# A change to a kernel

A Trainium2 kernel in Tile. Each change is traced through the code before it is run; then its result is given, and at the end why.

## The inputs

From the reference program:

~~~python
D_MODEL = 2048
BATCH = 1
SEQ = 256
DEPTH = 2
HEAD_DIM = 128
GRID_W = 64
BLOCK = 128
EPS = 1e-6
NEG_INF = -1e30
NA_HEADS = 8
NA_WIN_R = 8
NA_WIN_C = 16
GQ_HEADS = 8
GKV_HEADS = 2
ROPE_BASE = 10000.0
DIL_GROUPS = ((128, 1), (512, 4), (2048, 16))
DIL_HEADS_PER_GROUP = 4
DIL_HEADS = 12
ALIBI_MAX_EXP = 8.0
WA = NA_HEADS * HEAD_DIM
WB_Q = GQ_HEADS * HEAD_DIM
WB_KV = GKV_HEADS * HEAD_DIM
WC = DIL_HEADS * HEAD_DIM
WC_OUT = DIL_HEADS_PER_GROUP * HEAD_DIM
SPLIT_SIZES = (WA, WA, WA, WB_Q, WB_KV, WB_KV, WC, WC, WC, WA, WB_Q, WC_OUT, 3 * D_MODEL)
N_IN = WA * 4 + WB_Q * 2 + WB_KV * 2 + WC * 3 + WC_OUT + 3 * D_MODEL
kernel_name = "hybrid_gated_parallel_encoder"
_drawn_inputs = setup_inputs
def setup_inputs(seed: int = 0) -> dict:
    key = jax.random.key(seed)
    ks = jax.random.split(key, 12)
    f32 = jnp.float32
    return {
        "x": jax.random.normal(ks[0], (BATCH, SEQ, D_MODEL), f32),
        "pre_norm_g": 1.0 + 0.02 * jax.random.normal(ks[1], (DEPTH, D_MODEL), f32),
        "w_in": jax.random.normal(ks[2], (DEPTH, D_MODEL, N_IN), f32) * D_MODEL ** -0.5,
        "b_gate": 0.1 * jax.random.normal(ks[3], (DEPTH, 3 * D_MODEL), f32),
        "q_norm_g": 1.0 + 0.02 * jax.random.normal(ks[4], (DEPTH, HEAD_DIM), f32),
        "k_norm_g": 1.0 + 0.02 * jax.random.normal(ks[5], (DEPTH, HEAD_DIM), f32),
        "rpb": 0.1 * jax.random.normal(ks[6], (DEPTH, NA_HEADS, 2 * NA_WIN_R - 1, 2 * NA_WIN_C - 1), f32),
        "w_branch_a": jax.random.normal(ks[7], (DEPTH, WA, D_MODEL), f32) * WA ** -0.5,
        "w_branch_b": jax.random.normal(ks[8], (DEPTH, WB_Q, D_MODEL), f32) * WB_Q ** -0.5,
        "w_branch_c": jax.random.normal(ks[9], (DEPTH, WC_OUT, D_MODEL), f32) * WC_OUT ** -0.5,
        "w_out": jax.random.normal(ks[10], (DEPTH, D_MODEL, D_MODEL), f32) * D_MODEL ** -0.5,
        "post_norm_g": 1.0 + 0.02 * jax.random.normal(ks[11], (DEPTH, D_MODEL), f32),
    }
def setup_inputs(seed=0):
    import zlib
    import numpy as np
    out = dict(_drawn_inputs(seed))
    spreads = {}
    factors = {'q_norm_g': 8.0, 'k_norm_g': 8.0}
    for name, (base, spread) in spreads.items():
        noise = np.random.default_rng([zlib.crc32(name.encode()), seed]).standard_normal(out[name].shape)
        drawn = base * np.exp(spread * noise) if base else spread * noise
        out[name] = __import__('jax').numpy.asarray(drawn.astype(out[name].dtype))
    for name, factor in factors.items():
        out[name] = (out[name] * factor).astype(out[name].dtype)
    return out
~~~

## The kernel

This version passes the check below.

~~~python
from collections import deque
from contextlib import ExitStack
import numpy as np
import concourse.bass as bass
import concourse.tile as tile
from concourse import mybir
from concourse._compat import with_exitstack
F32 = mybir.dt.float32
FR = mybir.dt.float32r
BF16 = mybir.dt.bfloat16
I32 = mybir.dt.int32
AF = mybir.ActivationFunctionType
ALU = mybir.AluOpType
AX = mybir.AxisListType
PSUM = bass.MemoryType.PSUM
DEPTH, SEQ, DM, HD = 2, 256, 2048, 128
P = 128
GRID_W = 64
EPS = 1e-6
SCALE = HD ** -0.5
NEG = -1e30
WARM = 10
N_U = 47
LA_RAW, LA_HI, LA_LO = 6, 3, 2
LAG = 6
LA_UNIT, NEAR = 5, 4
UNITS = 2
class Blk:
    def __init__(self, w, nk, stat, evac, pre=None):
        self.w, self.nk, self.stat, self.evac, self.pre = w, nk, stat, evac, pre
        self.nc = nk // 2
        self.lag = False
        self.far = False
        self.twin = None
        self.twinned = False
        self.before = {}
        self.after = {}
    def pair(self, other):
        self.twin, other.twinned = other, True
    def at(self, when, key, f):
        getattr(self, when).setdefault(key, []).append(f)
class Unit:
    far = False
    def __init__(self, one, two, kc):
        self.one, self.two, self.kc = one, two, kc
        self.h, self.lo = {}, {}
@with_exitstack
def trunk(ctx, tc, x, xT, wpack, wbr_a, wbr_b, wbr_c, wout, pre_g, qk_g, bgate, post_g, abias,
          ident_d, rope_d, dist_d, x1, out):
    nc = tc.nc
    const = ctx.enter_context(tc.tile_pool(name="const", bufs=1))
    up = ctx.enter_context(tc.tile_pool(name="up", bufs=N_U))
    work = ctx.enter_context(tc.tile_pool(name="work", bufs=2))
    small = ctx.enter_context(tc.tile_pool(name="small", bufs=4))
    mm = ctx.enter_context(tc.tile_pool(name="mm", bufs=6, space=PSUM))
    aux = ctx.enter_context(tc.tile_pool(name="aux", bufs=1, space=PSUM))
    ctx.enter_context(tc.manual_schedule())
    def U(name, shape, dt=F32):
        return up.tile([P] + shape, dt, name=name, tag="u")
    def f32(ap):
        return ap.bitcast(F32)
    def pair(name, shape):
        return U(name + "h", shape, FR), U(name + "l", shape, FR)
    X = {}
    def load_x(l, nb):
        src = x if l == 0 else x1
        t = U("x", [2, 512])
        nc.sync.dma_start(out=t, in_=src[:, :, nb * 512:(nb + 1) * 512].rearrange("t p n -> p t n"))
        X[nb] = t
    gpre = const.tile([P, DEPTH * 16], F32, name="gpre")
    ident = const.tile([P, P], F32, name="ident")
    rope_c = const.tile([P, 2, 2, P], F32, name="rope_c")
    mhalf = const.tile([P, 8], F32, name="mhalf")
    nc.gpsimd.memset(mhalf, -0.5)
    nc.scalar.activation(mhalf[:, 0:1], mhalf[:, 0:1], AF.Copy)
    warm = U("warm", [2, 512], BF16)
    nc.vector.memset(warm, 0.0)
    wps = mm.tile([P, 512], F32, name="acc")
    for _ in range(WARM):
        nc.tensor.matmul(wps, lhsT=warm[:, 0, 0:P], rhs=warm[:, 1], start=True, stop=True)
    evq, light, heavy, active = deque(), deque(), deque(), []
    flow = dict(turn=0, tp=0, cool=0, hold=True, slot=0, split=9)
    def later(g, wait=0):
        light.append((flow["slot"] + wait, g))
    def step(g):
        return next(g, "end") != "end"
    def slot():
        n = 2
        flow["slot"] += 1
        while evq and n and not flow["hold"]:
            if not step(evq[0]):
                evq.popleft()
            n -= 1
        for g in list(active):
            if not step(g):
                active.remove(g)
        if light and light[0][0] < flow["slot"]:
            g = light.popleft()[1]
            if step(g):
                active.append(g)
        elif heavy and not light and not flow["cool"]:
            cool, g = heavy.popleft()
            flow["cool"] = cool
            if step(g):
                active.append(g)
        flow["cool"] = max(0, flow["cool"] - 1)
    def rsqrt(v, n):
        y = small.tile([P, n], F32, name="rs_y")
        nc.gpsimd.tensor_tensor(out=y, in0=v, in1=mhalf[:, :n], op=ALU.pow)
        return y
    def split(src, h, lo, scale=1.0):
        nc.scalar.activation(h, src, AF.Copy, scale=scale)
        if isinstance(scale, float) and scale == 1.0:
            nc.vector.tensor_tensor(out=lo, in0=src, in1=f32(h), op=ALU.subtract)
        else:
            nc.vector.scalar_tensor_tensor(lo, src, scale, f32(h), op0=ALU.mult, op1=ALU.subtract)
    def four_T(src):
        flow["tp"] += 1
        tp = aux.tile([P, 4, P], F32, name="tp", tag=("sc", "o")[flow["tp"] % 2])
        for j in range(4):
            nc.tensor.transpose(tp[:, j, :], src(j), ident)
        return tp
    def turn(srcs, n, tx):
        tt = U("tt", [4, 2, n * 32])
        for T in range(2):
            nc.vector.transpose(out=tt[:, :, T].rearrange("p j (h a) -> p h j a", h=n),
                                in_=srcs[T].rearrange("p (h b j) -> p h j b", h=n, j=4))
        run = 2 * n * 32
        flow["turn"] += 1
        d = nc.dram_tensor(f"turn{flow['turn']}", (4 * P, run), F32, kind="Internal").ap()
        nc.sync.dma_start(out=d.rearrange("(p j) r -> p j r", j=4), in_=tt.rearrange("p j t r -> p j (t r)"))
        yield
        yield
        tx.append(U("tx", [4, 2, n * 32]))
        nc.sync.dma_start(out=tx[0].rearrange("p i t r -> p i (t r)"), in_=d.rearrange("(i p) r -> p i r", i=4))
        yield
        yield
    def turned(tx, T, n):
        return tx[:, :, T].rearrange("p i (h a) -> p h i a", h=n)
    def squares(t, T):
        return t[:, :, T * P:(T + 1) * P].rearrange("p h (i a) -> p h i a", i=4)
    def mm3(out_, lhs, rhs, first, last):
        (lh, ll), (rh, rl) = lhs, rhs
        nc.tensor.matmul(out_, lhsT=lh, rhs=rh, start=first, stop=False)
        nc.tensor.matmul(out_, lhsT=lh, rhs=rl, start=False, stop=False)
        nc.tensor.matmul(out_, lhsT=ll, rhs=rh, start=False, stop=last)
    stream = []
    st = dict(raw=0, hi=0, lo=0, done=-1)
    RAW, HI, LO = {}, {}, {}
    order, ps = [], {}
    def emit_raw(i):
        b, kc = stream[i]
        if isinstance(b, Unit):
            if kc in "AB":
                x = (b.one, b.two)[kc == "B"]
                if b.kc == 0 and x.pre:
                    x.pre()
                RAW[b, kc] = U("raw", [2, 512])
                nc.sync.dma_start(out=RAW[b, kc], in_=x.w[b.kc].rearrange("p (k n) -> p k n", k=2))
            return
        if kc == 0 and b.pre:
            b.pre()
        t = U("raw", [2, 512])
        src = b.w[kc].rearrange("p (k n) -> p k n", k=2)
        if i < 2:
            for k in range(2):
                nc.sync.dma_start(out=t[:, k], in_=src[:, k])
        else:
            nc.sync.dma_start(out=t, in_=src)
        RAW[i] = t
    def emit_hi(i, ks=(slice(0, 2),)):
        b, kc = stream[i]
        if isinstance(b, Unit):
            return unit_hi(b, kc)
        HI[i] = U("wh", [2, 512], FR)
        for k in ks:
            nc.scalar.copy(HI[i][:, k], RAW[i][:, k])
    def emit_lo(i, ks=(slice(0, 2),)):
        b, kc = stream[i]
        if isinstance(b, Unit):
            return unit_lo(b, kc)
        LO[i] = U("wl", [2, 512], FR)
        for k in ks:
            nc.vector.tensor_tensor(out=LO[i][:, k], in0=RAW[i][:, k], in1=f32(HI[i][:, k]), op=ALU.subtract)
        del RAW[i]
    def minus(out_, a, b):
        nc.vector.tensor_tensor(out=out_, in0=a, in1=b, op=ALU.subtract)
    def unit_hi(u, what):
        if what == "B":
            r1, r2 = RAW[u, "A"], RAW[u, "B"]
            ta, tb = U("ta", [2, 512]), U("tb", [2, 512])
            minus(ta[:, 0], r2[:, 0], r1[:, 0])
            minus(ta[:, 1], r2[:, 1], ta[:, 0])
            minus(tb[:, 0], r2[:, 1], r2[:, 0])
            minus(tb[:, 1], r1[:, 1], ta[:, 1])
            RAW[u, "D"] = RAW.pop((u, "B"))
            RAW[u, "B"], RAW[u, "C"] = ta, tb
        if what == "D":
            u.h["D"] = U("wh", [2, 512], FR)
            for k, v in enumerate(u.all):
                nc.scalar.copy(u.h["D"][:, k], RAW[v, "D"][:, 1])
        else:
            u.h[what] = U("wh", [2, 512], FR)
            nc.scalar.copy(u.h[what], RAW[u, what])
    def unit_lo(u, what):
        u.lo[what] = U("wl", [2, 512], FR)
        if what == "D":
            for k, v in enumerate(u.all):
                minus(u.lo["D"][:, k], RAW[v, "D"][:, 1], f32(u.h["D"][:, k]))
                del RAW[v, "D"]
        else:
            minus(u.lo[what], RAW[u, what], f32(u.h[what]))
            del RAW[u, what]
    def ahead(i):
        n = len(stream)
        b = stream[i][0]
        la, room = (8, 13) if b.far else (0, 6)
        near = any(isinstance(x[0], Unit) for x in stream[i:i + NEAR])
        if near:
            la, room = LA_UNIT, 12
        for key, la, room, f in (("raw", max(LA_RAW, la + 3), 99, emit_raw),
                                 ("hi", max(LA_HI, la + 1), room, emit_hi),
                                 ("lo", max(LA_LO, la), room - 1, emit_lo)):
            most = 9 if key == "raw" else min(flow["split"], 2) if near else flow["split"]
            while most and st[key] < min(i + 1 + la, n, st["done"] + 1 + room):
                f(st[key])
                st[key] += 1
                most -= 1
    def run_half(i, T, ps):
        b, kc = stream[i]
        first = 2 * UNITS if b.twinned and T else -1 if b.twin or b.twinned else 0
        wh, wl = HI[i], LO[i]
        c = slice(T * P, (T + 1) * P)
        for k in range(2):
            kt = kc * 2 + k
            h, lo, j = b.stat(kt)
            mm3(ps, (h[:, j, c], lo[:, j, c]), (wh[:, k], wl[:, k]), kt == first, kt == b.nk - 1)
        if T == 1:
            del HI[i], LO[i]
            st["done"] = i
    def product(ps_, units, lhs, what, k, alone):
        for n, u in enumerate(units):
            x = units[0] if what == "D" else u
            h, lo = x.h[what], x.lo[what]
            q = n if what == "D" else k
            mm3(ps_, lhs(u), (h[:, q], lo[:, q]), n == 0, alone and n == len(units) - 1)
    def two_blocks(one, two):
        units = [Unit(one, two, kc) for kc in range(UNITS)]
        head = units[0]
        head.all = units
        j = len(stream)
        for u in units:
            stream.extend([(u, "A"), (u, "B")])
        p1 = len(stream)
        stream.append((one, UNITS))
        stream.extend((u, "C") for u in units)
        d = len(stream)
        stream.append((head, "D"))
        rest = len(stream)
        stream.append((two, UNITS))
        for kc in range(UNITS + 1, one.nc):
            stream.extend([(one, kc), (two, kc)])
        bank, keep = {}, {}
        def plain(n, T):
            def f(u):
                h, lo, jj = one.stat(u.kc * 2 + n)
                c = slice(T * P, (T + 1) * P)
                return h[:, jj, c], lo[:, jj, c]
            return f
        def comb(n):
            def f(u):
                t = one.combos[u.kc]
                return t[:, 0, n], t[:, 1, n]
            return f
        def new(*names):
            for n in names:
                bank[n] = mm.tile([P, 512], F32, name="acc")
            ps.update({(blk, T): bank[n] for n, blk, T in
                       (("a", one, 0), ("d", one, 1), ("c", two, 0), ("w", two, 1)) if n in bank})
        def total(n, x, y):
            nc.vector.tensor_tensor(out=keep[n], in0=x, in1=y, op=ALU.add)
        def room():
            t = U("keep", [2, 512])
            return t[:, 0], t[:, 1]
        def s1():
            new("p1", "p5")
            product(bank["p1"], units, plain(0, 0), "A", 0, True)
            product(bank["p5"], units, comb(0), "B", 0, True)
            keep["c11"], keep["p16"] = room()
            nc.scalar.copy(keep["c11"], bank.pop("p1"))
        def s2():
            new("a")
            product(bank["a"], units, plain(1, 0), "A", 1, False)
        def s3():
            new("p6")
            product(bank["p6"], units, comb(1), "B", 1, True)
            total("p16", bank.pop("p6"), keep["c11"])
            for u in units:
                for x in "AB":
                    del u.h[x], u.lo[x]
            st["done"] = p1 - 1
        def s4():
            new("d")
            product(bank["d"], units, plain(1, 1), "C", 1, False)
            keep["c12"], keep["c21"] = room()
            total("c12", bank.pop("p5"), keep["p16"])
        def s5():
            new("p7")
            product(bank["p7"], units, comb(2), "C", 0, True)
            for u in units:
                del u.h["C"], u.lo["C"]
            st["done"] = d - 1
        def s6():
            new("c")
            product(bank["c"], units, comb(3), "D", 0, False)
            del head.h["D"], head.lo["D"]
            st["done"] = d
            total("c21", bank["p7"], keep["p16"])
            keep["c22"] = keep.pop("p16")
            total("c22", bank.pop("p7"), keep["c12"])
            new("w")
        def whole(evac, of):
            def f(T, x):
                k = keep.pop(of[T])
                nc.vector.tensor_tensor(out=x, in0=x, in1=k, op=ALU.add)
                yield from evac(T, x)
            return f
        one.evac, two.evac = whole(one.evac, ("c11", "c21")), whole(two.evac, ("c12", "c22"))
        order.extend([(p1 - 1, s1), (p1, s2), (p1, 0), (p1, s3), (d - 1, s4), (p1, 1), (d, s5), (d, s6),
                      (rest, 0), (rest + 1, 0), (rest, 1), (rest + 1, 1)])
        order.extend((i, T) for i in range(rest + 2, len(stream)) for T in range(2))
    prev = {}
    def layer(l):
        blocks = []
        HT, YT, MT, SZ = {}, {}, {}, {}
        S = {}
        QT, KT, V = {}, {}, {}
        before = dict(prev)
        def sq_step(nb, T):
            if "ss0" not in S:
                S["ss0"] = small.tile([P, 2, 4], F32, name="ss0", bufs=2)
            junk = work.tile([P, 512], F32, name="junk", bufs=1)
            nc.scalar.activation(junk, X[nb][:, T], AF.Square, accum_out=S["ss0"][:, T, nb:nb + 1])
        def stats():
            v = small.tile([P, 2], F32, name="v0")
            nc.vector.tensor_reduce(out=v, in_=S["ss0"], axis=AX.X, op=ALU.add)
            nc.vector.tensor_scalar(v, v, 1.0 / DM, EPS, op0=ALU.mult, op1=ALU.add)
            y = rsqrt(v, 2)
            r = small.tile([P, 4, 2], F32, name="rsx", bufs=2)
            nc.vector.tensor_copy(r[:, 0], y)
            nc.vector.tensor_scalar(r[:, 1], y, SCALE, None, op0=ALU.mult)
            nc.vector.tensor_scalar(r[:, 2], y, 0.5, None, op0=ALU.mult)
            nc.vector.scalar_tensor_tensor(r[:, 3], y, 1.0 / HD, y, op0=ALU.mult, op1=ALU.mult)
            for i, key in enumerate(("rs", "rss", "rsh", "rs2")):
                S[key] = [r[:, i, T:T + 1] for T in range(2)]
            S["rsh2"] = r[:, 2]
            flow["hold"] = False
        def gain(kt):
            return gpre[:, l * 16 + kt:l * 16 + kt + 1]
        def ht_x(nb, js):
            t = S["xT", nb]
            if nb not in HT:
                HT[nb] = pair("hT", [4, 256])
            for j in js:
                split(t[:, j], HT[nb][0][:, j], HT[nb][1][:, j], scale=gain(nb * 4 + j))
        def ht_psum(nb, T):
            if nb not in HT:
                HT[nb] = pair("hT", [4, 256])
            h, lo = HT[nb]
            tp = four_T(lambda j: X[nb][:, T, j * P:(j + 1) * P])
            c = slice(T * P, (T + 1) * P)
            t = work.tile([P, 4, P], F32, name="s", bufs=2)
            g = gpre[:, l * 16 + nb * 4:l * 16 + nb * 4 + 4]
            for j in range(4):
                nc.scalar.activation(t[:, j], tp[:, j], AF.Copy, scale=g[:, j:j + 1])
            split(t, h[:, :, c], lo[:, :, c])
        def stat_h(kt):
            h, lo = HT[kt // 4]
            return h, lo, kt % 4
        def stat_y(ub):
            def f(kt):
                h, lo = YT[ub[kt // 4]]
                return h, lo, kt % 4
            return f
        def stat_m(kt):
            h, lo = MT[kt // 4]
            return h, lo, kt % 4
        def combos(stat, kc):
            h, lo, j = stat(2 * kc)
            t = U("cf", [2, 512])
            a = t[:, 0].rearrange("p (k n) -> p k n", k=2)
            c = t[:, 1].rearrange("p (k n) -> p k n", k=4)
            nc.vector.tensor_tensor(out=a, in0=f32(h[:, j:j + 2]), in1=f32(lo[:, j:j + 2]), op=ALU.add)
            a11, a21, a12, a22 = (a[:, k, T * P:(T + 1) * P] for k in range(2) for T in range(2))
            nc.vector.tensor_tensor(out=c[:, 0], in0=a21, in1=a22, op=ALU.add)
            minus(c[:, 1], c[:, 0], a11)
            minus(c[:, 2], a11, a21)
            minus(c[:, 3], a12, c[:, 1])
            r = U("cs", [2, 4, P], FR)
            split(c, r[:, 0], r[:, 1])
            return r
        CH, CM = {}, {}
        def proj(nb, evac, pre=None):
            b = Blk([wpack[l, nb, kc] for kc in range(8)], 16, stat_h, evac, pre)
            b.combos = CH
            blocks.append(b)
            return b
        def tr_job(dst, tok, n=4, then=None):
            tx = []
            yield from turn([tok[:, T] for T in range(2)], n, tx)
            for T in range(2):
                src = turned(tx[0], T, n)
                v = lambda t: squares(t[:, 0:n], T)
                if isinstance(dst, tuple):
                    split(src, v(dst[0]), v(dst[1]))
                else:
                    nc.scalar.copy(v(dst), src)
            if then:
                yield
                yield
                then()
        def evac_qk(store, key, which, two):
            tok = {}
            def f(T, ps):
                if T == 0:
                    tok[0] = U("tok", [2, 512])
                    store[key] = pair("qk", [4, 256]) if two else U("qkT", [4, 256])
                nc.scalar.activation(tok[0][:, T], ps, AF.Copy, scale=S[which][T])
                if T == 1:
                    later(tr_job(store[key], tok[0]))
                yield
            return f
        def evac_v(key, two, then=None):
            def f(T, ps):
                if T == 0:
                    V[key] = pair("v", [2, 512]) if two else U("v", [2, 512])
                if two:
                    split(ps, V[key][0][:, T], V[key][1][:, T], scale=S["rs"][T])
                else:
                    nc.scalar.activation(V[key][:, T], ps, AF.Copy, scale=S["rs"][T])
                if then and T == 1:
                    then()
                yield
            return f
        def evac_z(key):
            tok = {}
            def f(T, ps):
                if T == 0:
                    tok[0] = U("tok", [2, 512])
                    SZ[key] = U("z", [4, 256])
                z = tok[0][:, T]
                nc.scalar.activation(z, ps, AF.Tanh, scale=S["rsh"][T])
                nc.vector.scalar_tensor_tensor(z, z, 1.0, ps, op0=ALU.add, op1=ALU.mult)
                if T == 1:
                    later(tr_job(SZ[key], tok[0]), 1)
                yield
            return f
        def softmax(sc, p, n, w, f=None):
            nm = small.tile([P, n], F32, name="nm")
            nc.vector.tensor_reduce(out=nm, in_=sc, axis=AX.X, op=ALU.max, negate=True)
            if f is not None:
                nc.vector.tensor_tensor(out=nm, in0=nm, in1=f, op=ALU.mult)
            sm = small.tile([P, n], F32, name="sm")
            for i in range(n):
                nc.scalar.activation(p[:, i], sc[:, i], AF.Exp, bias=nm[:, i:i + 1],
                                     scale=1.0 if f is None else f[:, i:i + 1],
                                     accum_out=sm[:, i:i + 1])
            return sm
        def norm(p, sm, n, rsh):
            r = small.tile([P, n], F32, name="rsum")
            nc.vector.reciprocal(r, sm)
            nc.vector.tensor_tensor(out=r, in0=r, in1=rsh, op=ALU.mult)
            for i in range(n):
                nc.scalar.activation(p[:, i], p[:, i], AF.Copy, scale=r[:, i:i + 1])
        def gate(zb, hh, o, last):
            y = SZ[zb][:, hh]
            nc.vector.tensor_tensor(out=y, in0=o, in1=y, op=ALU.mult)
            if last:
                YT[zb] = pair("yT", [4, 256])
                split(SZ[zb], *YT[zb])
        def head_job(zb, hh, q, k, v, bias=None, f=None):
            sc = aux.tile([P, 2, 256], F32, name="sc")
            for T in range(2):
                c = slice(T * P, (T + 1) * P)
                mm3(sc[:, T], (q[0][:, c], q[1][:, c]), k, True, True)
            sp = U("sp", [2, 2, 256])
            s, p = sc, sp[:, 1]
            if bias is not None:
                s = sp[:, 0]
                nc.vector.tensor_tensor(out=s, in0=sc, in1=bias, op=ALU.add)
            sm = softmax(s, p, 2, 256, f=f)
            yield
            norm(p, sm, 2, S["rsh2"])
            yield
            yield
            tx = []
            yield from turn([p[:, T] for T in range(2)], 2, tx)
            pp = U("pp", [2, 2, 256], FR)
            ph, pl = pp[:, 0], pp[:, 1]
            for T in range(2):
                split(turned(tx[0], T, 2), squares(ph, T), squares(pl, T))
            yield
            yield
            o = aux.tile([P, 256], F32, name="o")
            for kk in range(2):
                mm3(o, v(kk), (ph[:, kk], pl[:, kk]), kk == 0, kk == 1)
            gate(zb, hh, o, hh == 3)
        def cols(pr, *ix):
            return pr[0][ix], pr[1][ix]
        ALL = slice(None)
        def job_a(u, hh, bias):
            q, k, v = QT["a", u], KT["a", u], V["a", u]
            d = slice(hh * P, (hh + 1) * P)
            return head_job(("a", u), hh, cols(q, ALL, hh), cols(k, ALL, hh),
                            lambda kk: cols(v, ALL, kk, d), bias=bias)
        def job_b(u, hh):
            d = slice(u * P, (u + 1) * P)
            return head_job(("b", u), hh, cols(QT["b", u], ALL, hh), cols(KT["b"], ALL, u),
                            lambda kk: cols(V["b"], ALL, kk, d), f=S["bf", u][:, hh])
        def job_c(hh, dist):
            q, k = [QT["c", g] for g in range(3)], [KT["c", g] for g in range(3)]
            v = [V["c", g] for g in range(3)]
            d = slice(hh * P, (hh + 1) * P)
            ps_ = []
            for T in range(2):
                c = slice(T * P, (T + 1) * P)
                sc = aux.tile([P, 1, 512], F32, name="sc")
                mm3(sc[:, 0, 0:256], cols(q[0], ALL, hh, c), cols(k[0], ALL, hh), True, True)
                for g in (1, 2):
                    nc.tensor.matmul(sc[:, 0, 128 + g * 128:256 + g * 128], lhsT=q[g][:, hh, c],
                                     rhs=k[g][:, hh, c], start=True, stop=True)
                sp = U("sp", [2, 1, 512])
                s, p = sp[:, 0], sp[:, 1]
                nc.vector.scalar_tensor_tensor(s[:, 0], dist[:, T], -(2.0 ** (-8.0 * (hh + 1) / 12)),
                                               sc[:, 0], op0=ALU.mult, op1=ALU.add)
                sm = softmax(s, p, 1, 512)
                ps_.append(p)
                yield
                norm(p, sm, 1, S["rsh"][T])
                if T == 0:
                    yield
            yield
            pp = U("pp", [2, 2, 256], FR)
            ph, pl = pp[:, 0], pp[:, 1]
            px = U("px", [2, 256])
            tx = []
            yield from turn([ps_[T][:, 0] for T in range(2)], 4, tx)
            for T in range(2):
                src = turned(tx[0], T, 4)
                split(src[:, 0:2], squares(ph, T), squares(pl, T))
                nc.scalar.copy(squares(px, T), src[:, 2:4])
            yield
            yield
            o = aux.tile([P, 256], F32, name="o")
            for kk in range(2):
                mm3(o, cols(v[0], ALL, kk, d), (ph[:, kk], pl[:, kk]), kk == 0, False)
            for T in range(2):
                c = slice(T * P, (T + 1) * P)
                for g in (1, 2):
                    nc.tensor.matmul(o[:, c], lhsT=v[g][:, T, d], rhs=px[:, g - 1, c],
                                     start=False, stop=T == 1 and g == 2)
            gate(("c", 0), hh, o, hh == 3)
        def a_unit(u):
            bias = {}
            def pre():
                for i in range(2):
                    b = U("abias", [2, 2, 256])
                    nc.sync.dma_start(out=b, in_=abias[l, u, i].rearrange("p (h t k) -> p h t k", h=2, t=2))
                    bias[i] = b
            def go():
                for hh in range(4):
                    heavy.append((3, job_a(u, hh, bias[hh // 2][:, hh % 2])))
            proj(18 + u, evac_z(("a", u)))
            proj(0 + u, evac_qk(QT, ("a", u), "rss", True))
            proj(2 + u, evac_qk(KT, ("a", u), "rs", True))
            proj(4 + u, evac_v(("a", u), True, go), pre=pre)
        def b_tables():
            gq = U("gq", [4, P])
            nc.sync.dma_start(out=gq, in_=bass.AP(tensor=qk_g.tensor, offset=qk_g.offset + l * 4 * P,
                                                  ap=[[0, P], [P, 4], [1, P]]))
            tb = U("ropeg", [4, 2, P])
            for i in range(4):
                nc.gpsimd.tensor_tensor(out=tb[:, i], in0=rope_c[:, i % 2],
                                        in1=gq[:, i:i + 1, :].to_broadcast([P, 2, P]), op=ALU.mult)
            S["rope"] = tb
        def rope(dst, ps, T, n, which):
            tb = S["rope"]
            ct, sn = tb[:, 2 * which, T], tb[:, 2 * which + 1, T]
            nc.vector.tensor_tensor(out=dst.rearrange("p (h d) -> p h d", h=n),
                                    in0=ps.rearrange("p (h d) -> p h d", h=n),
                                    in1=ct[:, None, :].to_broadcast([P, n, P]), op=ALU.mult)
            yield
            tm = work.tile([P, 512], F32, name="s", bufs=2)[:, :n * P]
            v5 = lambda ap: ap.rearrange("p (h a s i) -> p h a s i", h=n, a=2, s=2)
            s4 = sn.rearrange("p (a s i) -> p a s i", a=2, s=2)
            for s in range(2):
                nc.vector.tensor_tensor(out=v5(tm)[:, :, :, s, :], in0=v5(ps)[:, :, :, 1 - s, :],
                                        in1=s4[:, None, :, s, :].to_broadcast([P, n, 2, 32]), op=ALU.mult)
            nc.vector.tensor_tensor(out=dst, in0=dst, in1=tm, op=ALU.add)
            yield
        def head_norm(ps, T, n):
            ss = small.tile([P, n], F32, name="hss")
            for i in range(n):
                junk = work.tile([P, 512], F32, name="junk", bufs=1)
                nc.scalar.activation(junk[:, :P], ps[:, i * P:(i + 1) * P], AF.Square,
                                     accum_out=ss[:, i:i + 1])
            nc.vector.tensor_scalar(ss, ss, S["rs2"][T], EPS, op0=ALU.mult, op1=ALU.add)
            return rsqrt(ss, n)
        def evac_qb(u):
            tok = {}
            def f(T, ps):
                if T == 0:
                    tok[0] = U("tok", [2, 512])
                    S["bf", u] = small.tile([P, 4, 2], F32, name="bf", bufs=2)
                    QT["b", u] = pair("qk", [4, 256])
                y = head_norm(ps, T, 4)
                yield from rope(tok[0][:, T], ps, T, 4, 0)
                nc.vector.tensor_scalar(S["bf", u][:, :, T], y, S["rss"][T], None, op0=ALU.mult)
                if T == 1:
                    later(tr_job(QT["b", u], tok[0],
                                 then=lambda: heavy.extend((3, job_b(u, hh)) for hh in range(4))), 1)
            return f
        def evac_kvb(T, ps):
            if T == 0:
                vb, kb = U("vb", [2, 2, 256], FR), U("kb", [2, 2, 256], FR)
                V["b"] = vb[:, 0], vb[:, 1]
                KT["b"] = kb[:, 0], kb[:, 1]
                S["kb"] = U("tok", [2, 256])
            tok = S["kb"]
            split(ps[:, 256:512], V["b"][0][:, T], V["b"][1][:, T], scale=S["rs"][T])
            y = head_norm(ps, T, 2)
            yield from rope(tok[:, T], ps[:, 0:256], T, 2, 1)
            f = small.tile([P, 2], F32, name="kf")
            nc.vector.tensor_scalar(f, y, S["rs"][T], None, op0=ALU.mult)
            for i in range(2):
                t = tok[:, T, i * P:(i + 1) * P]
                nc.scalar.activation(t, t, AF.Copy, scale=f[:, i:i + 1])
            if T == 1:
                later(tr_job(KT["b"], tok, n=2), 1)
        def go_c():
            dist = U("dist", [2, 512])
            nc.sync.dma_start(out=dist, in_=dist_d)
            for hh in range(4):
                heavy.append((5, job_c(hh, dist)))
        def merge(nb):
            G, BG = {}, {}
            def pre(i):
                def f():
                    BG[i] = work.tile([P, 512], F32, name="bg", bufs=3)
                    nc.sync.dma_start(out=BG[i], in_=bass.AP(
                        tensor=bgate.tensor, offset=bgate.offset + l * 6144 + i * 2048 + nb * 512,
                        ap=[[0, P], [1, 512]]))
                return f
            def evac_g(i):
                def f(T, ps):
                    if T == 0:
                        G[i] = U("g", [2, 512])
                    g = G[i][:, T]
                    nc.vector.scalar_tensor_tensor(g, ps, S["rs"][T], BG[i], op0=ALU.mult, op1=ALU.add)
                    nc.scalar.activation(g, g, AF.Tanh, scale=0.5)
                    yield
                return f
            def mt_job():
                MT[nb] = pair("mT", [4, 256])
                return tr_job(MT[nb], G[0])
            def evac_p(i):
                def f(T, ps):
                    nc.vector.scalar_tensor_tensor(G[i][:, T], G[i][:, T], 1.0, ps, op0=ALU.add, op1=ALU.mult)
                    if i:
                        nc.vector.tensor_tensor(out=G[0][:, T], in0=G[0][:, T], in1=G[i][:, T], op=ALU.add)
                    if i == 1 and T == 1:
                        later(mt_job())
                    yield
                return f
            gs = [proj(23 + 4 * i + nb, evac_g(i), pre=pre(i)) for i in range(3)]
            gs[0].pair(gs[1])
            for i, w, nk, ub in ((0, wbr_a, 8, (("a", 0), ("a", 1))), (2, wbr_c, 4, (("c", 0),)),
                                 (1, wbr_b, 8, (("b", 0), ("b", 1)))):
                blocks.append(Blk([w[l, nb, kc] for kc in range(nk // 2)], nk, stat_y(ub), evac_p(i)))
        OG, PG, R3 = {}, {}, {}
        def x_new(nb, T):
            nc.vector.scalar_tensor_tensor(X[nb][:, T], OG[nb][:, T], R3[T], X[nb][:, T],
                                           op0=ALU.mult, op1=ALU.add)
            dst = out if l == DEPTH - 1 else x1
            nc.sync.dma_start(out=dst[T, :, nb * 512:(nb + 1) * 512], in_=X[nb][:, T])
        def out_block(nb):
            def pre():
                PG[nb] = work.tile([P, 512], F32, name="bg", bufs=3)
                nc.sync.dma_start(out=PG[nb], in_=bass.AP(
                    tensor=post_g.tensor, offset=post_g.offset + l * DM + nb * 512, ap=[[0, P], [1, 512]]))
                load_x(l, nb)
            def evac(T, ps):
                if nb == 0 and T == 0:
                    S["ss3"] = small.tile([P, 2, 4], F32, name="ss3", bufs=2)
                if T == 0:
                    OG[nb] = U("og", [2, 512])
                junk = work.tile([P, 512], F32, name="junk", bufs=1)
                nc.scalar.activation(junk, ps, AF.Square, accum_out=S["ss3"][:, T, nb:nb + 1])
                if nb == 2:
                    v = small.tile([P, 1], F32, name="v3", bufs=2)
                    nc.vector.tensor_reduce(out=v, in_=S["ss3"][:, T, 0:3], axis=AX.X, op=ALU.add)
                    nc.vector.tensor_scalar(v, v, 1.0 / DM, 4 * EPS, op0=ALU.mult, op1=ALU.add)
                    S["v3", T] = v
                if nb == 3:
                    v = S["v3", T]
                    nc.vector.scalar_tensor_tensor(v, S["ss3"][:, T, 3:4], 1.0 / DM, v, op0=ALU.mult, op1=ALU.add)
                    R3[T] = rsqrt(v, 1)
                nc.vector.tensor_tensor(out=OG[nb][:, T], in0=ps, in1=PG[nb], op=ALU.mult)
                if nb == 3:
                    if l == DEPTH - 1:
                        for k in range(4):
                            x_new(k, T)
                yield
            b = Blk([wout[l, nb, kc] for kc in range(8)], 16, stat_m, evac, pre)
            b.far = nb >= 2
            b.combos = CM
            blocks.append(b)
            return b
        first = proj(22, evac_z(("c", 0)))
        cb = [proj(9 + g, evac_qk(QT, ("c", g), "rss", g == 0)) for g in range(3)]
        cb += [proj(12 + g, evac_qk(KT, ("c", g), "rs", g == 0)) for g in range(3)]
        cb += [proj(15 + g, evac_v(("c", g), g == 0, go_c if g == 2 else None)) for g in range(3)]
        second = cb[0]
        for k in (1, 3, 5, 7):
            cb[k].pair(cb[k + 1])
        for kc in range(UNITS):
            second.at("after", (6 + kc, 0), lambda kc=kc: CH.update({kc: combos(stat_h, kc)}))
        a_unit(0)
        a_unit(1)
        b0 = proj(20, evac_z(("b", 0)))
        b0.at("after", (0, 1), b_tables)
        proj(8, evac_kvb)
        proj(6, evac_qb(0))
        proj(21, evac_z(("b", 1)))
        proj(7, evac_qb(1))
        for nb in range(4):
            merge(nb)
        outs = [out_block(nb) for nb in range(4)]
        outs[0].pair(outs[1])
        for kc in range(UNITS):
            blocks[-5].at("after", (1 + kc, 0), lambda kc=kc: CM.update({kc: combos(stat_m, kc)}))
        lastb = outs[3]
        lastb.lag = True
        if l == 0:
            S["ht_x"] = ht_x
        else:
            first.lag = first.far = True
            pl = before["last"]
            xn = before["x_new"]
            for blk, key, f, nb, T in (
                    (pl, (2, 1), xn, 0, 0), (pl, (2, 1), xn, 1, 0), (pl, (3, 1), ht_psum, 0, 0),
                    (pl, (4, 1), xn, 2, 0), (pl, (4, 1), ht_psum, 1, 0), (pl, (5, 1), xn, 3, 0),
                    (pl, (5, 1), ht_psum, 2, 0), (pl, (6, 1), ht_psum, 3, 0),
                    (first, (0, 0), xn, 0, 1), (first, (0, 0), xn, 1, 1), (first, (3, 0), ht_psum, 0, 1),
                    (first, (3, 0), xn, 2, 1), (first, (4, 0), ht_psum, 1, 1), (first, (4, 0), xn, 3, 1),
                    (first, (5, 0), ht_psum, 2, 1), (first, (6, 0), ht_psum, 3, 1)):
                blk.at("after", key, lambda f=f, nb=nb, T=T: f(nb, T))
            pl.at("before", (7, 0), lambda: flow.update(split=0))
            first.at("after", (1, 0), lambda: flow.update(split=1))
            first.at("after", (6, 0), lambda: flow.update(split=9))
            first.at("before", (0, 0), lambda: flow.update(hold=True))
        for nb in range(4):
            for T in range(2):
                second.at("after", (1 + nb, T), lambda nb=nb, T=T: sq_step(nb, T))
        second.at("after", (5,0), stats)
        prev.clear()
        prev["x_new"] = x_new
        prev["last"] = lastb
        return blocks, S
    S0 = None
    for l in range(DEPTH):
        bl, S = layer(l)
        S0 = S0 or S
        for b in bl:
            i = len(stream)
            if b.twin:
                two_blocks(b, b.twin)
            elif not b.twinned:
                stream += [(b, kc) for kc in range(b.nc)]
                if b.lag:
                    a = [(i + k, 0) for k in range(b.nc)]
                    c = [(i + k, 1) for k in range(b.nc)]
                    order += a[:LAG]
                    for k in range(b.nc - LAG):
                        order += [a[LAG + k], c[k]]
                    order += c[b.nc - LAG:]
                else:
                    order += [(i + k, T) for k in range(b.nc) for T in range(2)]
    nc.sync.dma_start(out=gpre, in_=pre_g)
    for i in range(8):
        nb, k = divmod(i, 2)
        if k == 0:
            S0["xT", nb] = U("xT", [4, 256])
        t, src = S0["xT", nb], xT[nb].rearrange("p (k n) -> p k n", k=4)
        nc.sync.dma_start(out=t[:, 2 * k:2 * k + 2], in_=src[:, 2 * k:2 * k + 2])
        if i < 7:
            emit_raw(i)
    for i in range(7, 7 + 4 + 2):
        if i >= 7 + 2:
            load_x(0, i - 7 - 2)
        emit_raw(i)
    st["raw"] = 11 + 2
    nc.sync.dma_start(out=ident, in_=ident_d)
    nc.sync.dma_start(out=rope_c, in_=rope_d)
    for i in range(7):
        S0["ht_x"](i // 2, (2 * (i % 2), 2 * (i % 2) + 1))
        ks = (0, 1) if i < 2 else (slice(0, 2),)
        emit_hi(i, ks)
        emit_lo(i, ks)
    S0["ht_x"](3, (2, 3))
    st["hi"] = st["lo"] = 7
    for i, T in order:
        b, kc = stream[i]
        if callable(T):
            ahead(i)
            T()
            if T.__name__ in ("s1", "s3", "s5"):
                slot()
            continue
        for f in b.before.get((kc, T), ()):
            f()
        if i > 0:
            ahead(i)
        if kc == 0:
            ps[b, T] = mm.tile([P, 512], F32, name="acc")
        run_half(i, T, ps[b, T])
        for f in b.after.get((kc, T), ()):
            f()
        if kc == b.nc - 1:
            evq.append(b.evac(T, ps.pop((b, T))))
        if T == 1 or b.lag:
            slot()
    while evq or active or light:
        slot()
def _tokens():
    T, s, i = np.meshgrid(np.arange(2), np.arange(2), np.arange(64), indexing="ij")
    return (4 * i + 2 * T + s).reshape(2, P)
def _shape_tables():
    tok = _tokens()
    half = HD // 4
    freqs = np.float32(10000.0) ** (-np.arange(half, dtype=np.float32) / np.float32(half))
    rope = np.zeros((P, 2, 2, 2, 2, half), np.float32)
    for a, pos in enumerate((tok // GRID_W, tok % GRID_W)):
        ang = (pos.astype(np.float32)[:, :, None] * freqs).astype(np.float32).transpose(1, 0, 2)
        for s in range(2):
            rope[:, 0, :, a, s] = np.cos(ang)
            rope[:, 1, :, a, s] = np.sin(ang) * (-1.0 if s == 0 else 1.0)
    rope = rope.reshape(P, 2, 2, P)
    dist = np.full((P, 2, 512), 1e31, np.float32)
    allt = tok.reshape(-1)
    for T in range(2):
        tq = tok[T][:, None]
        d = np.abs(tq - allt[None, :])
        dist[:, T, :256] = np.where(d <= 64, d, 1e31)
        for g, dil in ((1, 4), (2, 16)):
            tk = tok[T][None, :]
            d = np.abs(tq - tk) * 2.0 ** (-8.0 * 4 * g / 12)
            ok = (tq % dil == tk % dil) & (np.abs(tq - tk) // dil <= 64)
            dist[:, T, 128 + g * 128:256 + g * 128] = np.where(ok, d, 1e31)
    return rope, dist
def _bias_index():
    tok = _tokens()
    q = tok[:, :, None]
    k = tok.reshape(-1)[None, None, :]
    r, j, kr, c = q // GRID_W, q % GRID_W, k // GRID_W, k % GRID_W
    cs = np.clip(j - 8, 0, GRID_W - 16)
    ok = (c >= cs) & (c < cs + 16)
    idx = (kr - r + 7) * 31 + np.clip(c - j + 15, 0, 30)
    return np.where(ok, idx, 465)
def _pack(w):
    L, K, N = w.shape
    w = w.reshape(L, K // 256, 2, P, N // 512, 512)
    return np.ascontiguousarray(w.transpose(0, 4, 1, 3, 2, 5)).reshape(L, N // 512, K // 256, P, 1024)
def kernel(x, pre_norm_g, w_in, b_gate, q_norm_g, k_norm_g, rpb, w_branch_a, w_branch_b, w_branch_c,
           w_out, post_norm_g):
    import concourse.bacc as bacc
    from concourse.bass_utils import run_bass_kernel_spmd
    A = lambda a: np.asarray(a)
    tok = _tokens()
    flat = tok.reshape(-1)
    rope, dist = _shape_tables()
    swap = np.arange(P).reshape(2, 2, 32)[:, ::-1].reshape(P)
    qg, kg = A(q_norm_g), A(k_norm_g)
    table = np.concatenate([A(rpb).reshape(DEPTH, 8, 465), np.full((DEPTH, 8, 1), NEG, np.float32)], axis=2)
    ab = table[:, :, _bias_index()].reshape(DEPTH, 2, 2, 2, 2, P, 256).transpose(0, 1, 2, 5, 3, 4, 6)
    arrays = {
        "x": A(x)[0][flat].reshape(2, P, DM),
        "xT": A(x)[0][flat].T.reshape(4, 4, P, SEQ).transpose(0, 2, 1, 3).reshape(4, P, 1024),
        "wpack": _pack(A(w_in)),
        "wa": _pack(A(w_branch_a)),
        "wb": _pack(A(w_branch_b)),
        "wc": _pack(A(w_branch_c)),
        "wo": _pack(A(w_out)),
        "pre_g": A(pre_norm_g).reshape(DEPTH * 16, P).T,
        "qk_g": np.stack([qg, qg[:, swap], kg, kg[:, swap]], axis=1),
        "bgate": A(b_gate),
        "post_g": A(post_norm_g),
        "abias": ab.reshape(DEPTH, 2, 2, P, 1024),
        "ident": np.eye(P, dtype=np.float32),
        "rope": rope,
        "dist": dist,
    }
    nc = bacc.Bacc("TRN2", target_bir_lowering=False, num_devices=1)
    feed, args = {}, []
    for name, a in arrays.items():
        a = np.ascontiguousarray(a)
        feed[f"in_{name}_dram"] = a
        args.append(nc.dram_tensor(f"in_{name}_dram", a.shape, mybir.dt.from_np(a.dtype), kind="ExternalInput").ap())
    args.append(nc.dram_tensor("x1_dram", (2, P, DM), F32, kind="Internal").ap())
    args.append(nc.dram_tensor("out_0_dram", (2, P, DM), F32, kind="ExternalOutput").ap())
    with tile.TileContext(nc) as tc:
        trunk(tc, *args)
    r = run_bass_kernel_spmd(nc, [feed], core_ids=[0])
    o = r.results[0]["out_0_dram"].reshape(SEQ, DM)
    res = np.empty((1, SEQ, DM), np.float32)
    res[0, flat] = o
    return res
~~~

## The check

Each version is built for the chip and then run in the instruction-level simulator with its race detector on. The run must end, and the outputs must be finite and agree with the reference within bounds. A version can fail by a data race, a semaphore race, a deadlock, NaN or inf, wrong values, a read of memory that it has not written, or a refusal by the build. The simulator fills memory that was never written with NaN and refuses most reads of bytes that still belong to an earlier tile. Tile gives a tile its slot at its first write; tiles of one tag take their slots in the order in which the code first writes them, while other ready work may be reordered; a deadlock over slots is found when the kernel is built.

## Change 1, to the kernel above

~~~diff
--- before.py
+++ after.py
@@ -570,10 +570,10 @@
             def go():
                 for hh in range(4):
                     heavy.append((3, job_a(u, hh, bias[hh // 2][:, hh % 2])))
-            proj(18 + u, evac_z(("a", u)))
-            proj(0 + u, evac_qk(QT, ("a", u), "rss", True))
-            proj(2 + u, evac_qk(KT, ("a", u), "rs", True))
-            proj(4 + u, evac_v(("a", u), True, go), pre=pre)
+            z = proj(18 + u, evac_z(("a", u)))
+            z.pair(proj(0 + u, evac_qk(QT, ("a", u), "rss", True)))
+            k = proj(2 + u, evac_qk(KT, ("a", u), "rs", True))
+            k.pair(proj(4 + u, evac_v(("a", u), True, go), pre=pre))
         def b_tables():
             gq = U("gq", [4, P])
             nc.sync.dma_start(out=gq, in_=bass.AP(tensor=qk_g.tensor, offset=qk_g.offset + l * 4 * P,
~~~

### Trace

1. The diff has one hunk, in `a_unit`. Line 1 names `z`, the projection 18+u. Line 2 pairs `z` with q (0+u). Line 3 names `k` (2+u). Line 4 pairs `k` with v (4+u, with `pre` and `go`). Shapes and indices into `wpack` stay. What moves is the path: `two_blocks` now serves four blocks per unit, using tag "u" tiles, "acc" banks (6), `CH` combos and the `order`/`slot` sequence.

2. Are the combos ready? `one.combos` is `CH`, filled by `second.at("after", (6 + kc, 0), ...)` for kc 0 and 1. `second` is `cb[0]`, which runs before the a units, and the `cb` pairs already read the same dict. Both partners use `stat_h` with 16 k-tiles, so `Blk.nc` is 8 on both sides. Closed by that fill.

3. Does `pre` of v still run? `emit_raw` on Unit "B" with `b.kc == 0` takes `x = b.two` and calls `x.pre()`, so `bias[0]` and `bias[1]` are loaded. The later entries `(two, 2..7)` have kc above 0, so there is no second call. Closed.

4. PSUM: `s1`..`s6` hold up to p5, a, d, c, w plus one temporary bank. This is the sequence `cb[1]`..`cb[8]` runs, back to back, with evacuations draining in the early slots of the next pair. Bank names and in-place adds (`whole`) are independent of which evac is wrapped. No new access there.

5. The timing of evacuations is what changes. At the end of a pair, `order` has (one,7) T=0, T=1, then (two,7) T=0, T=1, and `slot()` runs after each T=1. In `slot`, `n = 2`; one evac takes one step to its `yield` and one to end, so one evac drains per slot. For k/v of u=0, call the slot after (k,7) T=1 slot 0:
   - slot 0: k T=0 (allocates `KT["a",0]` by `pair("qk", ...)`);
   - slot 1: k T=1, which calls `later(tr_job(...))`, so `light` holds (1, g);
   - slot 2 (after `s1` of unit 1): v T=0; `1 < 2`, so g is popped and stepped;
   - slot 3 (after `s3`): v T=1, whose `then()` is `go`.

6. When does `tr_job` write K? `turn` yields four times. Step 1 at slot 2 (store DMA), step 2 at slot 3, step 3 at slot 4 (load DMA), step 4 at slot 5, step 5 at slot 6, which reaches `split(src, v(dst[0]), v(dst[1]))`. That is the only writer of `KT["a",0]`.

7. Can a head job start before slot 6? `go` puts four `job_a` into `heavy` at slot 3. In that same slot, after `active` is stepped, `light` is empty, so the branch `elif heavy and not light and not flow["cool"]` is tested. It does not look at `active`, where g still sits.

8. Does an older heavy job or `cool` hold it back? `go_c` queued four `job_c` with cool 5 at the same slot 3 after the last c pair. A pair issues 16 slots: `s1`, `s3`, `s5`, (p1,1), (rest,1), (rest+1,1), and ten for kc 3..7. The z/q and k/v pairs therefore put `go` 32 slots after `go_c`. Four starts at spacing 5 need 15 slots plus a few lost to the z and q entries in `light`, and the last cool ends well before 32. The q transpose was queued at slot 3 of the k/v pair and is done. So `heavy` holds only the new jobs and cool is 0.

9. The first `head_job` step then runs at slot 3: `mm3(sc[:, T], (q[0][:, c], q[1][:, c]), k, True, True)` with `k = cols(KT["a",0], ALL, 0)`. The code issues this matmul three slots ahead of the split that first writes those tiles. Before the change v was a separate block of eight slots, so its `go` came after k's slot 6. Tile derives dependencies from earlier accesses, and no earlier write exists for it to order behind.

10. Could this be a race or a cycle instead? No write precedes the read in program order, so the later split is a write after read; the read itself has no producer and the tile has no slot. For u=1 the same spacing recurs, though cool and waiting heavy jobs may delay it; unit 0 is met first.

11. Weighing: combos, `pre`, banks and shapes hold. The K tiles being read at slot 3, first written at slot 6, is fixed by the Python emission order and so certain on every schedule. The forecast is a read of never-written memory; a refusal or deadlock over the unplaced tile is the lesser possibility.

Verdict before the run: it reads memory that it has not written, or goes out of bounds (chance of passing: 4 in 100).

### Result

The version read memory that it had not written, or went out of bounds.

~~~text
RuntimeError: Attempt to read data for sbuf tensor qkh_2847 (id: 564) accessed memory that's potentially conflicting with
  - wh_2789 (line 59, id: 549)
~~~

## Trying a fix

Step 9 found it: `qkh_2847` (id 564) is the K tile, read before its first write; the bytes potentially conflict with `wh_2789` (line 59, id 549), likely its slot's earlier tile. The repair must queue head jobs behind K's split; K's `then` does so, V being finished by then.

~~~diff
--- before.py
+++ after.py
@@ -420,5 +420,5 @@
                 yield
                 then()
-        def evac_qk(store, key, which, two):
+        def evac_qk(store, key, which, two, then=None):
             tok = {}
             def f(T, ps):
@@ -428,5 +428,5 @@
                 nc.scalar.activation(tok[0][:, T], ps, AF.Copy, scale=S[which][T])
                 if T == 1:
-                    later(tr_job(store[key], tok[0]))
+                    later(tr_job(store[key], tok[0], then=then))
                 yield
             return f
@@ -573,6 +573,6 @@
             z = proj(18 + u, evac_z(("a", u)))
             z.pair(proj(0 + u, evac_qk(QT, ("a", u), "rss", True)))
-            k = proj(2 + u, evac_qk(KT, ("a", u), "rs", True))
-            k.pair(proj(4 + u, evac_v(("a", u), True, go), pre=pre))
+            k = proj(2 + u, evac_qk(KT, ("a", u), "rs", True, go))
+            k.pair(proj(4 + u, evac_v(("a", u), True), pre=pre))
         def b_tables():
             gq = U("gq", [4, P])
~~~

For K, `tr_job` splits at slot 6 and calls `go` at slot 8, while V is complete at slot 3 and Q long before, so every score and value matmul follows its producers. All pairs stay. The risk is the 47 slots of tag "u": Q, K, V, bias and job tiles live about five slots longer beside the next pair's tiles. The load is close to the limit, but the c jobs already load a pair similarly. Chance of passing: 77 in 100.

The patched version passed the check.

The run confirms that the patched order builds and gives right values in the simulator; it was not run on a chip. The patch cures the fault: all four pairings stay, and it gives up only the head jobs' start in slot 3 for one in slot 8 at the earliest. `go` is tied to K's transposition, but to V still by slot spacing. `go_c` rests on the same kind of spacing, which no run tested alone.

## Why change 1 failed

The deciding rule, from the code, is that a consumer must be emitted after its producer: dependencies come from earlier accesses, and a read emitted first has no write to wait for.

What protected these lines before the change was distance. V was its own block of eight slots, so K's split fell in slot 6 and `go` in slot 9.

A chip would be harmed too: the emitted order lets the scores use another tile's data (not run).

The trace in hindsight. The forecast before the first run was right, and by the right cause. Steps 5 to 7 and 9 decided it.

Step 8 is false in "A pair issues 16 slots": three callables and twelve T=1 halves make 15, since (rest+1) is already kc 3. Its "32 slots after `go_c`" is therefore 30; four starts five apart still finish before that, so the conclusion stands.

Step 4 is false in "hold up to p5, a, d, c, w plus one temporary bank": `s4` pops p5 before c and w exist, so a pair's own names peak at four.

On step 10's question the result names a refused read, neither a race nor a cycle. The patched version keeps the pairs and passes, which bears out that the combos, banks and slots were sound and only the start of the head jobs was wrong.

To carry over. When blocks are paired or reordered under a hand-made emission schedule, count the slots from the job that writes a tile to the job that first reads it, and check whether the start condition tests that the writer has finished or merely that it has left the queue.
